# A change to a kernel

A Trainium2 kernel in Tile. Each change is traced through the code before it is run; then its result is given, and at the end why.

## The inputs

From the reference program:

~~~python
D_MODEL = 1024
BATCH = 1
SEQ = 512
DEPTH = 1
PLE_DIM = 256
MIX_WIDTH = D_MODEL
ATTN_WIDTH = MIX_WIDTH // 2
SGU_WIDTH = MIX_WIDTH - ATTN_WIDTH
HEAD_DIM = 64
N_ATTN_HEADS = ATTN_WIDTH // HEAD_DIM
N_SGU_GROUPS = 4
SGU_GROUP_DIM = SGU_WIDTH // N_SGU_GROUPS
SGU_CHUNK = 128
DILATION_PAIRS = ((128, 1), (512, 4), (2048, 16))
QBLK = 128
D_FF = ((8 * D_MODEL + 3 * 256 - 1) // (3 * 256)) * 256
PROJ_COLS = 3 * ATTN_WIDTH + 2 * SGU_WIDTH
EPS = 1e-6
NEG = -1e30
DEPTH_2 = 2
N_MIXERS = 2
N_A_LAYERS = (DEPTH_2 + 1) // 2
N_B_LAYERS = DEPTH_2 // 2
Q_BLOCK = 128
SB_HEADS = 16
SB_HEAD_DIM = D_MODEL // SB_HEADS
DSA_HEADS = 16
DSA_LATENT = 128
DSA_V_DIM = D_MODEL // DSA_HEADS
IDX_HEADS = 8
IDX_DIM = 64
TOPK_MAX = 256
DSA_IN = DSA_HEADS * DSA_LATENT + DSA_LATENT + IDX_HEADS * IDX_DIM + IDX_DIM + IDX_HEADS
NUM_BUCKETS = 32
MAX_DISTANCE = 128
FFN_DIM = 2816
CONV_W = 3
RMS_EPS = 1e-6
NEG_2 = -1e30
_drawn_inputs = setup_inputs
def setup_inputs(seed=0):
    out = dict(first_inputs(seed))
    for name, value in second_inputs(seed + 1).items():
        if name != "x":
            out[name + "_2"] = value
    return out
def setup_inputs(seed=0):
    import zlib
    import numpy as np
    out = dict(_drawn_inputs(seed))
    spreads = {}
    factors = {'sgu_ln_g': 3.478,
     'sgu_ln_b': 6.822,
     'b_pe_gate': 8.0,
     'ada_b_2': 6.372,
     'norm_mix_2': 6.356,
     'norm_ffn_2': 4.896,
     'dsa_q_norm_2': 8.0,
     'dsa_k_norm_2': 8.0,
     'rel_bias_2': 5.067,
     'ffn_conv_b_2': 8.0}
    for name, (base, spread) in spreads.items():
        noise = np.random.default_rng([zlib.crc32(name.encode()), seed]).standard_normal(out[name].shape)
        drawn = base * np.exp(spread * noise) if base else spread * noise
        out[name] = __import__('jax').numpy.asarray(drawn.astype(out[name].dtype))
    for name, factor in factors.items():
        out[name] = (out[name] * factor).astype(out[name].dtype)
    return out
~~~

## The kernel

This version passes the check below. Parts that the changes do not touch are left out, as marked.

~~~python
import math
from contextlib import ExitStack
import concourse.bass as bass
import concourse.tile as tile
from concourse import mybir
F32 = mybir.dt.float32
F32R = mybir.dt.float32r
BF16 = mybir.dt.bfloat16
AF = mybir.ActivationFunctionType
ALU = mybir.AluOpType
PSUM = bass.MemoryType.PSUM
P = 128
S = 512
NB = S // P
D = 1024
KD = D // P
DFF = 2816
KF = DFF // P
EPS = 1e-6
NEG = -1e30
SENT = -3.0e38
TOPK = 128
AH, SBH, DH, IH = 8, 16, 16, 8
UNIT = 1024
BANKS = {"mm": 3, "sc": 2, "po": 1}
COLS = {}
# ... lines 27 to 36 left out
NCOLS = _n
def t5_buckets():
    out = []
    for n in range(S):
        if n < 16:
            out.append(n)
        else:
            v = 16 + int(math.log(n / 16) / math.log(128 / 16) * 16)
            out.append(min(v, 31))
    return out
class K:
    def __init__(self, tc, a, stop=99):
        self.tc, self.nc, self.a, self.stop = tc, tc.nc, a, stop
        self.n = 0
        self.turn = 0
        self.last = None
    def t(self, pool, shape, dt=F32, tag="t", bufs=None):
        self.n += 1
        return pool.tile(list(shape), dt, name=f"{tag}_{self.n}", tag=tag, bufs=bufs)
    def order(self, on):
        self.last = [] if on else None
    def queue(self, ins):
        if self.last is not None:
            for before in self.last:
                self.tc.add_manual_dep(ins.ins, before.ins.name,
                                       mybir.DependencyInfo(mybir.DependencyClass.NoSync, mybir.DependencyReason.DATA),
                                       reason="issue order")
            self.last = [ins]
    def matmul(self, *args, **kw):
        self.queue(self.nc.tensor.matmul(*args, **kw))
    def transpose(self, *args):
        self.queue(self.nc.tensor.transpose(*args))
    def unit(self, src, widths=(512, 512), eng=None):
        nc = self.nc
        n = sum(widths)
        raw = self.t(self.wp, [P, UNIT], F32, "raw", bufs=4)
        nc.sync.dma_start(raw[:, :n], src[:, :n])
        out, c = [], 0
        for w in widths:
            hi = self.t(self.wp, [P, 512], F32R, "whi", bufs=7)
            lo = self.t(self.wp, [P, 512], F32R, "wlo", bufs=7)
            nc.scalar.copy(hi[:, :w], raw[:, c:c + w])
            (eng or nc.vector).tensor_sub(lo[:, :w], raw[:, c:c + w], hi[:, :w].bitcast(F32))
            out.append((hi, lo))
            c += w
        return out
    def mm3(self, out, wh, wl, xh, xl, start, stop):
        mm = self.matmul
        mm(out, wl, xh, start=start, stop=False)
        mm(out, wh, xh, start=False, stop=False)
        mm(out, wh, xl, start=False, stop=stop)
# ... lines 88 to 102 left out
    def slabs(self, pss, parts, xs, m=P, per=4, ks=None, n=None):
        for _ in self.slab_steps(pss, parts, xs, m, per, ks, n):
            pass
    def slab_steps(self, pss, parts, xs, m=P, per=4, ks=None, n=None):
        n = n or len(xs)
        pause = False
        for k in range(n) if ks is None else ks:
            xh, xl = xs[k]
            s = slice(k % per * m, k % per * m + m)
            for ps, w in zip(pss, parts):
                if pause:
                    yield
                pause = True
                hi, lo = w[k // per]
                self.mm3(ps, hi[:, s], lo[:, s], xh, xl, k == 0, k == n - 1)
    def tokmajor(self, pss, srcs, xs):
        for _ in self.tok_steps(pss, srcs, xs):
            pass
    def tok_steps(self, pss, srcs, xs):
        w = []
        for k in range(KD):
            xh, xl = xs(k) if callable(xs) else xs[k]
            if k % 2 == 0:
                w = self.unit(srcs[k // 2])
            hi, lo = w[k % 2]
            for tb in range(NB):
                ts = slice(tb * P, (tb + 1) * P)
                self.mm3(pss[tb], xh[:, ts], xl[:, ts], hi, lo, k == 0, k == KD - 1)
                if (k, tb) != (KD - 1, NB - 1):
                    yield
    def bank(self, tag):
        return self.t(self.pp, [P, S], F32, tag, bufs=BANKS[tag])
    def any_ps(self):
        self.turn = (self.turn + 1) % 5
        return self.bank("sc" if self.turn > 2 else "mm")
    def mm_ps(self):
        return self.bank("mm")
    def sc_ps(self):
        return self.bank("sc")
    def tr_ps(self):
        return self.t(self.pp, [P, 2, S], F32, "tt", bufs=1)[:, 0, :]
    def four(self):
        return [self.bank("mm"), self.bank("mm"), self.bank("mm"), self.bank("po")]
    def add_square(self, acc, src, pool=None, tag="acc", eng=None):
        if acc is None:
            return self.square(src, self.t(pool or self.sp, [P, S], F32, tag, bufs=1))
        (eng or self.nc.gpsimd).tensor_add(acc, acc, self.square(src))
        return acc
    def square(self, src, out=None):
        sq = self.t(self.sp, [P, S], F32, "sq", bufs=2) if out is None else out
        self.nc.scalar.activation(sq, src, AF.Square)
        return sq
    def rsqrt(self, x, tag="rc", bufs=3, scale=1.0, pool=None):
# ... lines 156 to 162 left out
        for k in range(3):
            z = self.t(pool or self.sp, [P, n], F32, tag, bufs=bufs) if k == 2 else y
            nc.vector.tensor_mul(t, y, y)
            nc.vector.scalar_tensor_tensor(t, t, -0.5, x, op0=ALU.mult, op1=ALU.mult)
# ... lines 167 to 170 left out
    def stats(self, src, ones, out=None):
        rc = self.norm_cols(src, ones)
        return rc, self.norm_rows(rc, out)
    def norm_cols(self, src, ones):
        nc = self.nc
        pc = self.tr_ps()
        for tb in range(NB):
            self.matmul(pc[:, tb:tb + 1], src[:, tb * P:(tb + 1) * P], ones[:, 0:1], start=True, stop=True)
        ms = self.t(self.sp, [P, NB], F32, "ms", bufs=2)
        nc.vector.tensor_scalar(ms, pc[:, :NB], EPS, None, op0=ALU.add)
        rc = self.t(self.sp, [P, NB], F32, "rc", bufs=3)
        nc.gpsimd.tensor_tensor(rc, ms, self.mhalf[:, :NB], op=ALU.pow)
        return rc
    def norm_rows(self, rc, out=None):
# ... lines 185 to 191 left out
        if out == "bc":
            R = self.t(self.cp, [P, D], F32, "bc", bufs=1)[:, :S]
        else:
            R = self.t(self.sp, [P, S], F32, "R", bufs=1) if out is None else out
        nc.vector.tensor_copy(R, pb)
        return R
    def split(self, src, i, kind="h", pool=None):
        pool = pool or self.xp
        hi = self.t(pool, [P, S], F32R, f"{kind}h{i}", bufs=1)
        lo = self.t(pool, [P, S], F32R, f"{kind}l{i}", bufs=1)
        self.nc.scalar.copy(hi, src)
        self.nc.vector.tensor_sub(lo, src, hi.bitcast(F32))
        return hi, lo
    def split_scaled(self, src, col, i, kind="h", pool=None):
        pool = pool or self.xp
        tags = (f"hl{2 * i}", f"hl{2 * i + 1}") if kind == "hl" else (f"{kind}h{i}", f"{kind}l{i}")
        hi, lo = (self.t(pool, [P, S], F32R, tag, bufs=1) for tag in tags)
        self.nc.scalar.activation(hi, src, AF.Copy, scale=col)
        self.nc.vector.scalar_tensor_tensor(lo, src, col, hi.bitcast(F32), op0=ALU.mult, op1=ALU.subtract)
        return hi, lo
    def col(self, name, i=0):
        c = COLS[name] + i
        return self.consts[:, c:c + 1]
    def build(self):
        tc, nc, a = self.tc, self.nc, self.a
        with ExitStack() as ctx:
            cp = ctx.enter_context(tc.tile_pool(name="const", bufs=1))
            self.wp = ctx.enter_context(tc.tile_pool(name="w", bufs=1))
            self.xp = ctx.enter_context(tc.tile_pool(name="x", bufs=1))
            self.sp = ctx.enter_context(tc.tile_pool(name="small", bufs=1))
            self.dp = ctx.enter_context(tc.tile_pool(name="dram", bufs=1, space=bass.MemoryType.DRAM))
            self.pp = ctx.enter_context(tc.tile_pool(name="banks", bufs=1, space=PSUM))
            self.cp = cp
            X = [self.t(self.xp, [P, S], F32, f"X{k}") for k in range(KD)]
# ... lines 226 to 245 left out
            self.c_row = self.dp.tile([1, D], F32, name="c_row", tag="c_row")
# ... lines 247 to 251 left out
            X, M, R = self.mixer_a(X)
# ... lines 253 to 270 left out
    def dump(self, X):
        for k in range(KD):
            self.nc.sync.dma_start(self.a["out"][:, k], X[k])
    def mixer_a(self, X):
        tc, nc, a = self.tc, self.nc, self.a
        xs = []
        def take(k):
            if k:
                nc.sync.dma_start(X[k], a["x"][:, k])
            xs.append(self.split_scaled(X[k], self.col("ln_pre_mix", k), k))
            return xs[k]
        with ExitStack() as ctx:
            mp = ctx.enter_context(tc.tile_pool(name="mixa", bufs=1))
            gctx = ctx.enter_context(ExitStack())
            pm2 = gctx.enter_context(tc.tile_pool(name="gate", bufs=1))
# ... lines 286 to 294 left out
            V = []
# ... lines 296 to 326 left out
            RB = self.t(pm2, [P, 4, P], F32, "RB")
# ... lines 328 to 353 left out
            at = ctx.enter_context(tc.tile_pool(name="atta", bufs=1))
# ... lines 355 to 357 left out
            def project(i, j):
                ps = self.mm_ps()
                yield from self.slab_steps([ps], [self.unit(w0[12 + 2 * i + j])], xs)
                if j == 0:
                    self.stack_q(qs[i % 2], ps, -0.125, R0)
                else:
                    ks[i] = self.stack_k(at, ps, R0)
            bias = {}
            def block(h, qb):
                if qb == 0:
                    bias[h] = self.t(at, [P, S], F32, "Bt", bufs=1)
                    nc.vector.scalar_tensor_tensor(bias[h], dist, 2.0 ** (-8.0 * (h + 1.0) / AH), base, op0=ALU.mult, op1=ALU.add)
                L = (qb + 1) * P
                ps = self.sc_ps()
                self.stacked(ps, qs[h // 2 % 2], ks[h // 2], h % 2, qb)
                sb = self.t(at, [P, S], F32, "sb", bufs=2)
                nm = self.t(at, [P, 1], F32, "nm", bufs=3)
                nc.vector.tensor_tensor_reduce(sb[:, :L], ps[:, :L], bias[h][:, S - L:], scale=1.0,
                                               scalar=3.0e38, op0=ALU.add, op1=ALU.min, accum_out=nm)
                return self.softmax(at, sb, nm, L, -1.0)
            def av(i, A):
                o, tr, mul = self.av(at, A, lambda kb, h: V[kb][:, (2 * i + h) * 64:(2 * i + h + 1) * 64], nc.scalar.copy)
                def end():
                    if i < 2:
                        ms[i] = self.split_scaled(o, self.col("attn_out_norm", i), i, "m", mp)
                    else:
                        ms[i] = self.split_scaled(o, self.col("attn_out_norm", i), i, "hl")
                    aacc[0] = self.add_square(aacc[0], o)
                return tr, mul, end
# ... lines 387 to 418 left out
            for n in range(8):
                if n < 3:
                    ps = pss[n]
                else:
                    ps = self.mm_ps()
                    self.slabs([ps], [self.unit(a["w_out"][n][:, :512], (512,))], ms[:4])
                m = self.t(at, [P, S], F32, "sb", bufs=2)
                nc.vector.tensor_mul(m, ps, Ra)
                nc.vector.tensor_add(M[n], M[n], m)
                macc = self.add_square(macc, M[n], eng=nc.vector if n == 7 else None)
                if n:
                    nc.scalar.mul(M[n - 1], M[n - 1], self.col("ln_post_mix", n - 1))
            nc.scalar.mul(M[7], M[7], self.col("ln_post_mix", 7))
        _, R = self.stats(macc, self.ones1k, out="bc")
        return X, M, R
    def attend(self, pairs, block, av, filler, budget, ahead=0):
        A = None
        self.order(True)
        for _ in range(ahead):
            next(filler, None)
        for i in range(-1, pairs):
# ... lines 440 to 451 left out
            if i >= 0:
                mul(NB - 1)
                end()
            A = nxt
        for _ in filler:
            pass
        self.order(False)
    def stack_q(self, out, src, scale, R=None):
        nc = self.nc
        if R is not None:
            f = self.t(self.sp, [P, S], F32, "sq", bufs=2)
            nc.vector.scalar_tensor_tensor(f, src, scale, R, op0=ALU.mult, op1=ALU.mult)
            src, scale = f, 1.0
        for h in range(2):
            hs, other = slice(h * 64, h * 64 + 64), slice(64 - h * 64, 128 - h * 64)
            nc.scalar.activation(out[hs, h, :], src[hs], AF.Copy, scale=scale)
            nc.vector.scalar_tensor_tensor(out[other, h, :], src[hs], scale, out[hs, h, :].bitcast(F32),
                                           op0=ALU.mult, op1=ALU.subtract)
    def stack_k(self, pool, src, R=None):
        nc = self.nc
        k = self.t(pool, [P, 2, 2, S], F32R, "k", bufs=2)
        if R is not None:
            f = self.t(self.sp, [P, S], F32, "sq", bufs=2)
            nc.vector.tensor_mul(f, src, R)
            src = f
        for h in range(2):
            hs, other = slice(h * 64, h * 64 + 64), slice(64 - h * 64, 128 - h * 64)
            nc.scalar.copy(k[hs, h, 0, :], src[hs])
            nc.vector.tensor_sub(k[hs, h, 1, :], src[hs], k[hs, h, 0, :].bitcast(F32))
            nc.sync.dma_start(k[other, h].bitcast(F32), k[hs, h].bitcast(F32))
        return k
    def stacked(self, ps, q, k, h, qb, stop=True):
        n = max((qb + 1) * P, 256)
        for j in (1, 0):
            self.matmul(ps[:, :n], q[:, h, qb * P:(qb + 1) * P], k[:, h % k.shape[1], j, :n], start=j == 1, stop=stop and j == 0)
    def post(self, X, M, R, k):
        self.nc.vector.tensor_mul(M[k], M[k], R)
        self.nc.vector.tensor_add(X[k], X[k], M[k])
    def dilated_bias(self, pool, keep):
        nc = self.nc
        dist = self.t(keep, [P, S], F32, "dist")
        nc.gpsimd.iota(dist, pattern=[[-1, S]], base=S - P, channel_multiplier=1, allow_small_or_imprecise_dtypes=True)
        cnt = self.t(pool, [P, S], F32, "cnt")
        nc.vector.memset(cnt, 0.0)
        nc.vector.tensor_scalar(cnt, dist, 128.0, None, op0=ALU.is_le)
        for r in (4, 16):
            eq = self.t(pool, [P, S], F32, "eq", bufs=1)
            di = self.t(pool, [P, S], mybir.dt.int32, "di", bufs=1)
            nc.gpsimd.iota(di, pattern=[[-1, S]], base=S, channel_multiplier=1)
            nc.vector.tensor_single_scalar(di, di, r - 1, op=ALU.bitwise_and)
            nc.vector.tensor_copy(eq, di)
            nc.vector.tensor_scalar(eq, eq, 0.0, None, op0=ALU.is_equal)
            nc.vector.tensor_add(cnt, cnt, eq)
        base = self.t(keep, [P, S], F32, "lbase")
        t2 = self.t(pool, [P, S], F32, "lt2")
        nc.vector.tensor_scalar(base, cnt, 0.0, 1e30, op0=ALU.is_equal, op1=ALU.mult)
        for c in (2, 3):
            nc.vector.tensor_scalar(t2, cnt, float(c), -math.log(c), op0=ALU.is_equal, op1=ALU.mult)
            nc.vector.tensor_add(base, base, t2)
        nc.gpsimd.affine_select(base, base, pattern=[[-1, S]], compare_op=ALU.is_ge, fill=1e30,
                                base=S - P, channel_multiplier=1)
        return dist, base
    def softmax(self, pool, sb, nm, L, sign):
        nc = self.nc
        e = self.t(pool, [P, L], F32, f"A{L}", bufs=4)
        den = self.t(pool, [P, 1], F32, "den", bufs=3)
        nc.scalar.activation(e, sb[:, :L], AF.Exp, bias=nm, scale=sign, accum_out=den)
        rd = self.t(pool, [P, 1], F32, "rd", bufs=2)
        nc.vector.reciprocal(rd, den)
        nc.vector.tensor_scalar(e, e, rd, None, op0=ALU.mult)
        return e
    def av(self, pool, A, V, copy):
        nc = self.nc
        out, at = self.bank("po"), {}
        def tr(kb):
            n = S - kb * P
            pt = self.t(self.pp, [P, 2, S], F32, "tt", bufs=1)
            for h in range(2):
                for qb in range(kb, NB):
                    self.transpose(pt[:, h, (qb - kb) * P:(qb - kb + 1) * P], A[h][qb][:, kb * P:(kb + 1) * P], self.ident)
            at[kb] = self.t(pool, [P, 2, S], F32, "AT", bufs=2)
            if copy is None:
                nc.vector.tensor_copy(at[kb][:, 0, :n], pt[:, 0, :n])
                nc.scalar.copy(at[kb][:, 1, :n], pt[:, 1, :n])
            else:
                copy(at[kb][:, :, :n], pt[:, :, :n])
        def mul(kb):
            for h in range(2):
                self.matmul(out[h * 64:h * 64 + 64, kb * P:], V(kb, h), at[kb][:, h, :S - kb * P], start=kb == 0, stop=kb == NB - 1)
        return out, tr, mul
    def ffn_a(self, X, M, R):
        tc, nc, a = self.tc, self.nc, self.a
        acc, xs = None, []
        with tc.tile_pool(name="ffn", bufs=1) as fp:
            ps = self.four()
            w = self.units([a["w_gate_up"][i] for i in range(4)])
            for k in range(KD):
                self.post(X, M, R, k)
                xs.append(self.split_scaled(X[k], self.col("ln_pre_ffn", k), k))
            self.slabs(ps, w, xs)
            for k in range(KD):
                acc = self.add_square(acc, X[k])
            _, R = self.stats(acc, self.ones1k)
            self.ada = self.ada_steps(0)
            hs = []
            for n in range(KF):
                if n > 1:
                    for j in range(2):
                        ps.append(self.any_ps())
                        self.slabs(ps[-1:], [self.unit(a["w_gate_up"][2 * n + j])], xs)
                        self.step()
                pg, pu = ps[:2]
                ps = ps[2:]
                g = self.t(fp, [P, S], F32, "g", bufs=2)
                nc.vector.tensor_mul(g, pg, R)
                nc.scalar.activation(g, g, AF.Silu)
                u = self.t(fp, [P, S], F32, "u", bufs=2)
                nc.vector.tensor_mul(u, pu, R)
                nc.gpsimd.tensor_mul(g, g, u)
                hs.append(self.split(g, n, "H", fp))
            es = []
            for k in range(2):
                e = self.t(self.sp, [P, S], F32, "sq", bufs=2)
                nc.scalar.dma_start(e, a["p"][:, k])
                hi = self.t(fp, [P, S], F32R, "g", bufs=2)
                lo = self.t(fp, [P, S], F32R, "u", bufs=2)
                nc.scalar.copy(hi, e)
                nc.vector.tensor_sub(lo, e, hi.bitcast(F32))
                es.append((hi, lo))
            M, macc = [], None
            for n in range(8):
                ps = self.down(a["w_down"][n], hs)
                macc = self.add_square(macc, ps, eng=nc.vector if n == 7 else None)
                M.append(self.t(self.xp, [P, S], F32, f"hh{n}", bufs=1))
                nc.scalar.mul(M[n], ps, self.col("ln_post_ffn", n))
                self.step(2)
            _, R = self.stats(macc, self.ones1k, out="psum")
            E = []
            for n in range(8):
                if n % 4 == 0:
                    w = self.unit(a["w_pe_proj"][n // 4], (512, 512))
                ps = self.bank("sc" if n % 2 else "mm")
                hi, lo = w[n % 4 // 2]
                c = n % 2 * 256
                self.slabs([ps], [[(hi[:, c:], lo[:, c:])]], es)
                e = self.t(fp, [P, S], F32, f"Hh{n}", bufs=1)
                nc.scalar.copy(e, ps)
                E.append(e)
            ps = self.four()
            w = self.units([a["w_pe_gate"][i] for i in range(4)])
            xs = []
            for k in range(KD):
                self.post(X, M, R, k)
                xs.append(self.split(X[k], 8 + k, "H", fp))
            if self.stop == 2:
                return "stop"
            self.begin()
            for n in range(8):
                if n == 0:
                    self.slabs(ps, w, xs)
                elif n > 3:
                    ps = [self.mm_ps()]
                    self.slabs(ps, [self.unit(a["w_pe_gate"][n])], xs)
                g = self.t(fp, [P, S], F32, "g", bufs=2)
                nc.scalar.activation(g, ps.pop(0), AF.Sigmoid, bias=self.col("b_pe_gate", n))
                nc.vector.tensor_mul(g, g, E[n])
                nc.vector.tensor_add(X[n], X[n], g)
                self.finish(X, n, 0)
                self.step()
    def down(self, src, hs):
        ps = self.any_ps()
        w = self.unit(src[:, :1024]) + self.unit(src[:, 1024:2048]) + self.unit(src[:, 2048:], (512, 256))
        self.slabs([ps], [w], hs)
        return ps
    def broadcast_row(self, src):
        cb = self.t(self.cp, [P, D], F32, "bc", bufs=1)
        self.nc.sync.dma_start(cb, src)
        return cb
    def step(self, n=1):
        for _ in range(n):
            next(self.ada, None)
    def dots(self, jobs):
        nc, raw = self.nc, None
        for i, (src, row, out) in enumerate(jobs):
            raw = self.t(self.wp, [P, D], F32, "ada", bufs=1)
            nc.sync.dma_start(raw, src)
            yield
            self.tc.keep_in_program_order(
                nc.vector.tensor_tensor_reduce(raw, raw, row, scale=1.0, scalar=0.0, op0=ALU.mult, op1=ALU.add, accum_out=out))
    def ada_steps(self, l):
        nc, a = self.nc, self.a
        cb = self.broadcast_row(bass.AP(tensor=self.c_row.tensor, offset=self.c_row.offset, ap=[[0, P], [1, D]]))
        mod = self.mod[l]
        yield from self.dots([(a["ada_w"][l, f], cb, mod[:, f:f + 1]) for f in range(48)])
        c = COLS[f"ada_b{l}"]
        nc.vector.tensor_add(mod, mod, self.consts[:, c:c + 48])
        for j, norm in enumerate(("norm_mix", "norm_ffn")):
            c = COLS[f"{norm}{l}"]
            nc.vector.scalar_tensor_tensor(self.A[2 * l + j], mod[:, 24 * j + 8:24 * j + 16], 1.0, self.consts[:, c:c + KD],
                                           op0=ALU.add, op1=ALU.mult)
        pt = self.tr_ps()
        self.transpose(pt[:48, :P], mod, self.ident)
        rows = self.t(self.sp, [P, S], F32, "sq", bufs=2)[:48, :P]
        nc.scalar.copy(rows, pt[:48, :P])
        flat = self.dp.tile([48, P], F32, name=f"mods{l}", tag=f"mods{l}")
        nc.sync.dma_start(flat, rows)
        for j in range(2):
            b = 2 * l + j
            sh = self.broadcast_row(bass.AP(tensor=flat.tensor, offset=flat.offset + 24 * j * P, ap=[[0, P], [1, D]]))
            yield from self.dots([(a["w_first"][b, i], sh, self.bsh[b][:, i:i + 1]) for i in range(4)])
    def begin(self):
        self.acc, self.xd = None, []
    def finish(self, X, n, b):
        self.xd.append(self.split_scaled(X[n], self.A[b][:, n:n + 1], n))
        self.acc = self.add_square(self.acc, X[n])
    def residual(self, X, n, ps, l, gate, b):
        self.nc.vector.scalar_tensor_tensor(X[n], ps, self.mod[l][:, gate * 8 + n:gate * 8 + n + 1], X[n],
                                            op0=ALU.mult, op1=ALU.add)
        if b < 4:
            self.finish(X, n, b)
        else:
            self.nc.sync.dma_start(self.a["out"][:, n], X[n])
    def enter(self, X, b, ws):
        nc = self.nc
        pss = [self.bank("mm"), self.bank("mm"), self.bank("sc"), self.bank("po")]
        w = self.units(ws)
        self.slabs(pss, w, self.xd, ks=range(0, 2))
        rc = self.norm_cols(self.acc, self.ones1k)
        self.slabs(pss, w, self.xd, ks=range(2, 4))
        R = self.norm_rows(rc)
        self.slabs(pss, w, self.xd, ks=range(4, KD))
        def slab(i, out=None, raw=False):
            u = self.t(self.sp, [P, S], F32, "sq", bufs=2) if out is None else out
            nc.vector.tensor_mul(u, pss[i], R)
            if raw:
                return u, self.bsh[b][:, i:i + 1]
            nc.scalar.activation(u, u, AF.Identity, bias=self.bsh[b][:, i:i + 1])
            return u
        mod, sh = self.mod[b // 2], 24 * (b % 2)
        def operand(pool, tag):
            xs = []
            for k in range(KD):
                hi = self.t(self.xp, [P, S], F32R, f"hh{k}", bufs=1)
                lo = self.t(self.xp, [P, S], F32R, f"hl{k}", bufs=1)
                f = self.t(pool, [P, S], F32, tag(k), bufs=1)
                (nc.gpsimd if k % 4 else nc.vector).tensor_mul(f, X[k], R)
                nc.vector.tensor_scalar(f, f, self.A[b][:, k:k + 1], mod[:, sh + k:sh + k + 1], op0=ALU.mult, op1=ALU.add)
                nc.scalar.copy(hi, f)
                nc.vector.tensor_sub(lo, f, hi.bitcast(F32))
                xs.append((hi, lo))
            return xs
        return slab, operand
    def project(self, X, src, ms, l, gate, b):
        state = {}
        def start(k):
            if not state:
                state.update(ps=[self.mm_ps() for _ in range(3)], w=self.units([src[i] for i in range(3)]), k=0)
            for j in range(state["k"], k):
                yield from self.slab_steps(state["ps"], state["w"], ms, ks=[j], n=KD)
                yield
            state["k"] = k
        def fourth(k):
            state["ps"].append(self.sc_ps())
            state["w"].append(self.unit(src[3]))
            yield from self.slab_steps(state["ps"][3:], state["w"][3:], ms, ks=range(k), n=KD)
            yield
        def rest():
            self.begin()
            ps, w = state["ps"], state["w"]
            self.slabs(ps, w, ms, ks=range(state["k"], KD))
            for n in range(KD):
                if not ps:
                    ps = [self.mm_ps()]
                    self.slabs(ps, [self.unit(src[n])], ms)
                self.residual(X, n, ps.pop(0), l, gate, b)
        return start, fourth, rest
    def mixer_sb(self, X):
        tc, nc, a = self.tc, self.nc, self.a
        with tc.tile_pool(name="sb", bufs=1) as mp:
            w = a["sb_w_in"]
            slab, operand = self.enter(X, 0, [w[8 + i] for i in range(4)])
            identb = self.t(mp, [P, P], BF16, "identb")
            nc.vector.tensor_copy(identb, self.ident)
            dmask = self.t(mp, [P, S], F32, "keep", bufs=2)[:, :P]
            nc.vector.memset(dmask, 0.0)
            nc.gpsimd.affine_select(dmask, dmask, pattern=[[-1, P]], compare_op=ALU.is_gt, fill=NEG, base=0, channel_multiplier=1)
            dmaskb = self.t(mp, [P, P], BF16, "dmaskb")
            nc.vector.tensor_copy(dmaskb, dmask)
            zero = self.t(mp, [P, 1], F32, "zero")
            nc.vector.memset(zero, 0.0)
            V = [self.t(mp, [P, 1024], F32, f"v{tb}") for tb in range(NB)]
            qs, ks = [self.t(mp, [P, 2, S], F32R, f"qs{b}") for b in range(2)], {}
            def take(i, j, src):
                if j == 0:
                    self.stack_q(qs[i % 2], src, 0.125)
                else:
                    ks[i] = self.stack_k(mp, src)
            xs = operand(mp, lambda k: f"mh{k}" if k < 6 else f"ml{k - 6}")
            for i in range(2):
                for j in range(2):
                    take(i, j, slab(2 * i + j))
            def values(half, pv):
                yield from self.tok_steps(pv, [w[4 * half + i] for i in range(4)], xs)
                for tb in range(NB):
                    nc.scalar.copy(V[tb][:, half * 512:(half + 1) * 512], pv[tb])
            ms = []
            def block(h, qb):
                L = (qb + 1) * P
                ps = self.sc_ps()
                self.stacked(ps, qs[h // 2 % 2], ks[h // 2], h % 2, qb, False)
                self.matmul(ps[:, L - P:L], identb, dmaskb, start=False, stop=True)
                keep = self.t(mp, [P, S], F32, "keep", bufs=2)
                nc.scalar.activation(keep[:, :L], ps[:, :L], AF.Sigmoid, scale=-1.0)
                beta = self.t(mp, [P, L], F32, f"A{L}", bufs=4)
                nc.scalar.activation(beta, ps[:, :L], AF.Sigmoid)
                nc.vector.tensor_tensor_scan(keep[:, :L][:, ::-1], keep[:, :L][:, ::-1], zero.to_broadcast([P, L]), 1.0,
                                             op0=ALU.mult, op1=ALU.add)
                nc.gpsimd.tensor_mul(beta[:, :L - 1], beta[:, :L - 1], keep[:, 1:L])
                return beta
            def av(i, A):
                o, tr, mul = self.av(mp, A, lambda kb, h: V[kb][:, (2 * i + h) * 64:(2 * i + h + 1) * 64], None if i == 7 else nc.vector.tensor_copy)
                def end():
                    if i < 6:
                        ms.append(self.split(o, i, "m", mp))
                        return
                    m = self.t(mp, [P, 2, 2, S], F32R, "k", bufs=2)
                    nc.scalar.copy(m[:, 0, 0, :], o)
                    nc.vector.tensor_sub(m[:, 0, 1, :], o, m[:, 0, 0, :].bitcast(F32))
                    ms.append((m[:, 0, 0, :], m[:, 0, 1, :]))
                return tr, mul, end
            def filler():
                tt = self.t(self.pp, [P, 2, S], F32, "tt", bufs=1)
                yield from values(1, [tt[:, 0, :], tt[:, 1, :], self.bank("po"), self.mm_ps()])
                yield
                for i in range(2, 8):
                    for j in (1, 0):
                        pq = self.mm_ps()
                        yield from self.slab_steps([pq], [self.unit(w[8 + 2 * i + j])], xs)
                        take(i, j, pq)
                        yield
                yield from start(KD - 1)
                yield from fourth(KD - 1)
            for _ in values(0, [self.mm_ps(), self.mm_ps(), self.mm_ps(), self.sc_ps()]):
                pass
            start, fourth, rest = self.project(X, a["sb_w_out"], ms, 0, 2, 1)
            self.attend(SBH // 2, block, av, filler(), (38, 16, 16, 16, 16, 16, 10, 12, 16))
            rest()
    def ffn_conv(self, X, l):
        tc, nc, a = self.tc, self.nc, self.a
        with tc.tile_pool(name="ffn", bufs=1) as fp:
            w = a["ffn_w_up"][l]
            cc = self.t(fp, [P, 4, 44], F32, "conv")
            nc.sync.dma_start(cc, a["conv"][l])
            slab, operand = self.enter(X, 2 * l + 1, [w[i] for i in range(4)])
            xs = operand(fp, lambda k: f"Hh{14 + k}")
            if l == 0:
                self.ada = self.ada_steps(1)
            hs = []
            for n in range(KF):
                ys = []
                for j in range(2):
                    if n < 2:
                        ps = slab(2 * n + j)
                    else:
                        ps = self.any_ps()
                        self.slabs([ps], [self.unit(w[2 * n + j])], xs)
                        self.step(1 + j * (n % 2))
                    f = j * KF + n
                    y = self.t(fp, [P, S], F32, "gu"[j], bufs=2)
                    tap = [cc[:, t, f:f + 1] for t in range(3)]
                    nc.scalar.activation(y, ps, AF.Identity, bias=cc[:, 3, f:f + 1], scale=tap[2])
                    for d in (1, 2):
                        nc.vector.scalar_tensor_tensor(y[:, d:], ps[:, :S - d], tap[2 - d], y[:, d:], op0=ALU.mult, op1=ALU.add)
                    ys.append(y)
                g, u = ys
                nc.scalar.activation(g, g, AF.Silu)
                nc.gpsimd.tensor_mul(g, g, u)
                hs.append(self.split(g, n, "H", fp))
            self.begin()
            for n in range(8):
                ps = self.down(a["ffn_w_down"][l, n], hs)
                self.step()
                self.residual(X, n, ps, l, 5, 2 * l + 2)
    def mixer_dsa(self, X):
        tc, nc, a = self.tc, self.nc, self.a
        with ExitStack() as ctx:
            Tw = self.Tw
            mp = ctx.enter_context(tc.tile_pool(name="dsa", bufs=1))
            w = a["dsa_w_in"]
            slab, operand = self.enter(X, 2, [w[i] for i in range(4)])
            xs = operand(mp, lambda k: f"q{8 + k}")
            lat = slab(0, self.t(mp, [P, S], F32, "q13"))
            def index_query(i, u, bias):
                q = self.t(mp, [P, 2, S], F32R, f"v{i}")
                for h in range(2):
                    hs, other = slice(h * 64, h * 64 + 64), slice(64 - h * 64, 128 - h * 64)
                    nc.scalar.activation(q[hs, h, :], u[hs], AF.Identity, bias=bias[hs])
                    nc.vector.scalar_tensor_tensor(q[other, h, :], u[hs], bias[hs], q[hs, h, :].bitcast(F32),
                                                   op0=ALU.add, op1=ALU.subtract)
                return q
            qi = [index_query(i, *slab(1 + i, raw=True)) for i in range(3)]
            pq = self.mm_ps()
            self.slabs([pq], [self.unit(w[4])], xs)
            q = self.t(mp, [P, 2, S], F32R, "v3")
            self.stack_q(q, pq, 1.0)
            qi.append(q)
            pk = self.mm_ps()
            self.slabs([pk[:72]], [self.unit(w[5], (288, 288))], xs, m=72)
            ki = self.t(mp, [P, 1, 2, S], F32R, "AT", bufs=2)
            for h in range(2):
                hs = slice(h * 64, h * 64 + 64)
                nc.scalar.copy(ki[hs, 0, 0, :], pk[0:64])
                if h == 0:
                    nc.vector.tensor_sub(ki[hs, 0, 1, :], pk[0:64], ki[hs, 0, 0, :].bitcast(F32))
                else:
                    nc.scalar.copy(ki[hs, 0, 1, :], ki[0:64, 0, 1, :].bitcast(F32))
            wiT = self.t(mp, [P, S], F32, "Th", bufs=2)[:IH]
            nc.scalar.mul(wiT, pk[64:72], IH ** -0.5)
            pw = self.tr_ps()
            for qb in range(NB):
                self.transpose(pw[:, qb * IH:(qb + 1) * IH], wiT[:, qb * P:(qb + 1) * P], self.ident[:IH, :IH])
            wi = self.t(mp, [P, NB, IH], F32, "wi")
            nc.vector.tensor_copy(wi, pw[:, :NB * IH].rearrange("p (b h) -> p b h", b=NB))
            work = [None] * NB
            for qb in range(1, NB):
                L = (qb + 1) * P
                isc = self.t(mp, [P, L], F32, f"isc{qb}")
                for h in range(IH):
                    ps = self.sc_ps()
                    self.stacked(ps, qi[h // 2], ki, h % 2, qb)
                    r = self.t(mp, [P, S], F32, "sb", bufs=2)
                    nc.scalar.activation(r[:, :L], ps[:, :L], AF.Relu)
                    if h == 0:
                        nc.vector.tensor_scalar(isc[:, :L], r[:, :L], wi[:, qb, 0:1], None, op0=ALU.mult)
                    else:
                        nc.vector.scalar_tensor_tensor(isc[:, :L], r[:, :L], wi[:, qb, h:h + 1], isc[:, :L],
                                                       op0=ALU.mult, op1=ALU.add)
                nc.gpsimd.affine_select(isc[:, L - P:L], isc[:, L - P:L], pattern=[[-1, P]], compare_op=ALU.is_ge,
                                        fill=NEG, base=0, channel_multiplier=1)
                work[qb] = isc
            def rounds(n):
                for _ in range(n):
                    for qb in range(1, NB):
                        L = (qb + 1) * P
                        m8 = self.t(mp, [P, 8], F32, "m8", bufs=8)
                        nc.vector.max(m8, work[qb][:, :L])
                        nc.vector.match_replace(work[qb][:, :L], m8, work[qb][:, :L], SENT)
            ones32 = self.t(mp, [P, 32], F32, "ones32")
            nc.vector.memset(ones32, 1.0 / DH / 8)
            Q, rq = [], []
            def query(h, n):
                pq = self.mm_ps()
                yield from self.slab_steps([pq], [self.unit(w[6 + h], eng=nc.gpsimd)], xs)
                q = self.t(mp, [P, S], F32, f"q{h}")
                nc.scalar.copy(q, pq)
                Q.append(q)
                rounds(n)
            def norms(h):
                rows = self.t(self.sp, [P, S], F32, "R", bufs=1)
                for j in range(4):
                    sq = self.square(Q[h - 3 + j])
                    yield
                    pn, js = self.sc_ps(), slice(j * 32, (j + 1) * 32)
                    self.matmul(pn[js], ones32, sq, start=True, stop=True)
                    nc.scalar.copy(rows[js], pn[js])
                yield
                yield
                pt = self.sc_ps()
                for qb in range(NB):
                    self.transpose(pt[:, qb * P:(qb + 1) * P], rows[:, qb * P:(qb + 1) * P], self.ident)
                ms_ = self.t(mp, [P, NB, 4], F32, "qms", bufs=2)
                nc.vector.tensor_scalar(ms_, pt.rearrange("p (b j r) -> p b j r", b=NB, j=4)[:, :, :, 0], EPS, None, op0=ALU.add)
                r_ = self.rsqrt(ms_.rearrange("p b j -> p (b j)"), f"rq{h // 4}", 1, 128.0 ** -0.5, mp)
                rq.append(r_.rearrange("p (b j) -> p b j", b=NB))
            for h in range(4):
                for _ in query(h, 2):
                    pass
            for _ in norms(3):
                pass
            Rk = self.t(mp, [P, S], F32, "bm", bufs=2)
            self.stats(self.square(lat), self.ones128, out=Rk)
            gg = self.t(mp, [P, 1], F32, "gg")
            nc.vector.tensor_mul(gg, self.col("dsa_q_norm"), self.col("dsa_k_norm"))
            kn = self.t(mp, [P, S], F32, "kn")
            nc.vector.scalar_tensor_tensor(kn, lat, gg, Rk, op0=ALU.mult, op1=ALU.mult)
            lh = self.t(mp, [P, S], F32R, "q14")
            ll = self.t(mp, [P, S], F32R, "q15")
            nc.scalar.copy(lh, lat)
            nc.vector.tensor_sub(ll, lat, lh.bitcast(F32))
            wu = self.unit(a["dsa_w_uv"])
            V = [self.t(mp, [P, 1024], F32, f"v{tb}") for tb in range(NB)]
            for half in range(2):
                for tb in range(NB):
                    ts = slice(tb * P, (tb + 1) * P)
                    ps = self.mm_ps()
                    self.mm3(ps, lh[:, ts], ll[:, ts], wu[half][0], wu[half][1], True, True)
                    nc.scalar.copy(V[tb][:, half * 512:(half + 1) * 512], ps)
            for h in range(4, 8):
                for _ in query(h, 2):
                    pass
            for _ in norms(7):
                pass
            pick = [None] * NB
            for qb in range(NB):
                L = (qb + 1) * P
                if qb == 0:
                    pk_ = self.t(mp, [P, L], F32, "pick0")
                    nc.vector.memset(pk_, 0.0)
                else:
                    pk_ = work[qb]
                    nc.vector.tensor_scalar(pk_[:, :L], work[qb][:, :L], SENT, NEG, op0=ALU.not_equal, op1=ALU.mult)
                nc.gpsimd.affine_select(pk_[:, L - P:L], pk_[:, L - P:L], pattern=[[-1, P]], compare_op=ALU.is_ge,
                                        fill=NEG, base=0, channel_multiplier=1)
                pick[qb] = pk_
            ms = []
            Ts = {}
            def block(h, qb):
                if qb == 0:
                    Ts[h] = self.t(mp, [P, S], F32, "Th", bufs=2)
                    nc.sync.dma_start(Ts[h], bass.AP(tensor=Tw.tensor, offset=Tw.offset + h * 1024, ap=[[1, P], [1, S]]))
                L = (qb + 1) * P
                ps = self.sc_ps()
                self.matmul(ps[:, :L], Q[h][:, qb * P:(qb + 1) * P], kn[:, :L], start=True, stop=True)
                bm = self.t(mp, [P, S], F32, "bm", bufs=2)
                nc.gpsimd.tensor_add(bm[:, :L], Ts[h][:, :L][:, ::-1], pick[qb][:, :L])
                sb = self.t(mp, [P, S], F32, "sb", bufs=2)
                nc.vector.scalar_tensor_tensor(sb[:, :L], ps[:, :L], rq[h // 4][:, qb, h % 4:h % 4 + 1], bm[:, :L],
                                               op0=ALU.mult, op1=ALU.add)
                nm = self.t(mp, [P, 1], F32, "nm", bufs=4)
                nc.vector.tensor_reduce(nm, sb[:, :L], axis=mybir.AxisListType.X, op=ALU.max, negate=True)
                return self.softmax(mp, sb, nm, L, 1.0)
            def av(i, A):
                o, tr, mul = self.av(mp, A, lambda kb, h: V[kb][:, (2 * i + h) * 64:(2 * i + h + 1) * 64], nc.scalar.copy)
                def end():
                    hi = self.t(mp, [P, S], F32R, f"q{2 * i}")
                    lo = self.t(mp, [P, S], F32R, f"q{2 * i + 1}")
                    nc.scalar.copy(hi, o)
                    nc.vector.tensor_sub(lo, o, hi.bitcast(F32))
                    ms.append((hi, lo))
                return tr, mul, end
            def filler():
                norm = iter(())
                for h in range(8, 16):
                    for _ in query(h, 0):
                        yield
                        next(norm, None)
                    yield
                    if h in (11, 15):
                        norm = norms(h)
                for _ in start(KD - 1):
                    yield
                    next(norm, None)
                yield from fourth(KD - 1)
            start, fourth, rest = self.project(X, a["dsa_w_out"], ms, 1, 2, 3)
            self.attend(DH // 2, block, av, filler(), (14, 12, 12, 10, 12, 12, 5, 5, 12))
            rest()
    def rel_bias(self, pool):
        nc, a = self.nc, self.a
        rb = self.t(self.cp, [DH, 32], F32, "rb")
        nc.gpsimd.dma_start(rb, a["rel_bias"])
        row = self.t(pool, [P, 2, S], F32, "AT", bufs=2).rearrange("p a b -> p (a b)")[:DH]
        b = t5_buckets()
        runs = []
        for x in range(1024):
            v = b[min(max(x - P + 1, 0), S - 1)]
            if runs and runs[-1][0] == v:
                runs[-1][2] = x + 1
            else:
                runs.append([v, x, x + 1])
        for v, x0, x1 in runs:
            nc.gpsimd.tensor_copy(row[:, x0:x1], rb[:, v:v + 1].to_broadcast([DH, x1 - x0]))
        self.Tw = self.dp.tile([DH, 1024], F32, name="Tw", tag="Tw")
        nc.gpsimd.dma_start(self.Tw, row)
def lay_out(i):
    import numpy as np
    def c(x):
        return np.ascontiguousarray(x)
    def fm(w):
        k, n = w.shape
        return c(w.reshape(k // P, P, n // P, P).transpose(2, 1, 0, 3).reshape(n // P, P, k))
    def tm(w):
        m = w.shape[1] // 512
        return c(w.reshape(4, 2, P, m, 512).transpose(3, 0, 2, 1, 4).reshape(4 * m, P, 1024))
    def pairs(a, b):
        return c(np.stack([fm(a), fm(b)], 1).reshape(-1, P, a.shape[0]))
    def cols(v):
        return v.reshape(-1, P).T
# ... lines 1039 to 1069 left out
    for l in range(2):
        if l == 0:
            first += [sb[:, x:x + P] for x in (0, 1024, P, 1024 + P)]
        else:
            first += [ds[:, 2048 + x:2048 + x + P] for x in (0, P, 2 * P, 3 * P)]
        first += [up[l][:, x:x + P] for x in (0, DFF, P, DFF + P)]
# ... lines 1076 to 1082 left out
    o["conv"] = c(np.concatenate([i["ffn_conv_w_2"], i["ffn_conv_b_2"][:, None]], 1).reshape(2, 4, 44, P).transpose(0, 3, 1, 2))
    o["consts"] = c(np.concatenate([cols(parts[n] if n in parts else i[n]) for n in COLS], 1))
    return o
def kernel(_stop=99, **inputs):
# ... lines 1087 to 1091 left out
    for name, v in lay_out(inputs).items():
        arrays[f"in_{name}"] = v
        args[name] = nc.dram_tensor(f"in_{name}", v.shape, mybir.dt.from_np(v.dtype), kind="ExternalInput").ap()
    args["out"] = nc.dram_tensor("out_x", (P, KD, S), F32, kind="ExternalOutput").ap()
# ... lines 1096 to 1101 left out
~~~

## The check

Each version is built for the chip and then run in the instruction-level simulator with its race detector on. The run must end, and the outputs must be finite and agree with the reference within bounds. A version can fail by a data race, a semaphore race, a deadlock, NaN or inf, wrong values, a read of memory that it has not written, or a refusal by the build. The simulator fills memory that was never written with NaN and refuses most reads of bytes that still belong to an earlier tile. Tile gives a tile its slot at its first write; tiles of one tag take their slots in the order in which the code first writes them, while other ready work may be reordered; a deadlock over slots is found when the kernel is built.

## Change 1, to the kernel above

~~~diff
--- before.py
+++ after.py
@@ -649,6 +649,8 @@
             c = COLS[f"{norm}{l}"]
             nc.vector.scalar_tensor_tensor(self.A[2 * l + j], mod[:, 24 * j + 8:24 * j + 16], 1.0, self.consts[:, c:c + KD],
                                            op0=ALU.add, op1=ALU.mult)
+        for _ in range(3):
+            yield
         pt = self.tr_ps()
         self.transpose(pt[:48, :P], mod, self.ident)
         rows = self.t(self.sp, [P, S], F32, "sq", bufs=2)[:48, :P]
@@ -815,7 +817,7 @@
                     else:
                         ps = self.any_ps()
                         self.slabs([ps], [self.unit(w[2 * n + j])], xs)
-                        self.step(1 + j * (n % 2))
+                        self.step(0 if n < 5 else 1 + j)
                     f = j * KF + n
                     y = self.t(fp, [P, S], F32, "gu"[j], bufs=2)
                     tap = [cc[:, t, f:f + 1] for t in range(3)]
@@ -830,7 +832,7 @@
             self.begin()
             for n in range(8):
                 ps = self.down(a["ffn_w_down"][l, n], hs)
-                self.step()
+                self.step(2)
                 self.residual(X, n, ps, l, 5, 2 * l + 2)
     def mixer_dsa(self, X):
         tc, nc, a = self.tc, self.nc, self.a
~~~

### Trace

1. The hunks.
- Hunk 1, `ada_steps`: three `yield`s are added after the `self.A` writes and before `pt = self.tr_ps()`. Touches the step count of `self.ada`, tags "tt", "sq", "bc", "ada", `mods{l}`, `self.bsh`.
- Hunk 2, `ffn_conv` up loop: the step count becomes `0 if n < 5 else 1 + j`. Moves the writes of `mod[1]`, `A[2]`, `A[3]`.
- Hunk 3, `ffn_conv` down loop: `self.step(2)` replaces `self.step()`. Moves the same writes relative to `residual` and `finish`.

2. What each `next` emits. `dots` issues the DMA into `raw`, yields, and emits the reduce on the next call. Call 1 emits `cb` and the DMA of job 0. Call k (2 to 48) emits reduce k-2 and DMA k-1. Call 49 emits reduce 47, `tensor_add(mod, mod, ...)` and both `self.A[2 * l + j]` writes.
Before the change, call 49 ran on through the transpose to the first `w_first` DMA. The eight `w_first` jobs then ended at call 57, with `bsh[2l+1][:, 3]`.
After the change, call 49 stops at the first yield, calls 50 and 51 are empty, and call 52 emits the transpose, `flat`, `sh` and the first DMA. Calls 53 to 56 write `bsh[2l][:, 0:4]`; calls 57 to 60 write `bsh[2l+1][:, 0:4]`. The generator now needs 60 calls.

3. Layer 0, `ffn_a`, unchanged but driving the longer generator. Up loop: n = 2 to 21, two calls each, 40. Down loop: 8 × 2 = 16, total 56. Gate loop: one per n, calls 57 to 64.
Is `A[0]` written before `finish(X, n, 0)`? Call 49 falls in down trip n = 4 (calls 49, 50), before the gate loop. Are the `bsh` columns complete? `bsh[0]` ends at call 56, and `bsh[1]` ends at call 60, gate trip n = 3, ahead of `enter` in `mixer_sb`. 64 ≥ 60 closes this.

4. Tag "tt" in layer 0. Before the change call 49 held the transpose; now call 52, down trip n = 5. `pt` is read at once by `nc.scalar.copy(rows, ...)`, and `stats(..., out="psum")` comes after the loop, so no live R holds the slot. `rows` on "sq" is read only by the DMA into `flat`, in the same call, so its slot is freed without depending on later code.

5. Layer 1, `ffn_conv` with l = 0, old count. Even n gave 1 + 1 = 2, odd n gave 1 + 2 = 3. For n = 2 to 21: 10 × 2 + 10 × 3 = 50. Call 49 lay inside the up loop, and 50 + 8 = 58 covered the 57 needed.

6. New count. n = 2, 3, 4 give 0. n = 5 to 21 is 17 trips of 1 + 2 = 3, total 51. Trip n = 5 makes calls 1 to 3, n = 13 makes 25 to 27, n = 21 makes 49 (j = 0) and 50, 51 (j = 1).
The question: is `A[2]` written before its first read? That read is in down trip n = 0: `residual(X, n, ps, l, 5, 2 * l + 2)` has b = 2 < 4, so `finish` reads `self.A[2][:, 0:1]`. Call 49 at n = 21, j = 0 is traced before it, so the write precedes the read in program order and Tile draws the dependency. The margin is two calls. `residual` also reads `self.mod[0][:, 40 + n]`, finished in `ffn_a`.

7. Down loop, new count: calls 52 to 67. Trip n = 0 makes 52 and 53, n = 1 makes 54 and 55, n = 2 makes 56 and 57, n = 4 makes 60 and 61. Call 60 writes the last `bsh[3]` column. `bsh[2]` is first read in `mixer_dsa` through `slab`, `bsh[3]` in the second `ffn_conv`; both come later. Calls past the end return through `next(self.ada, None)`. With l = 1 the generator is spent, so every step is empty, and `step(0)` runs no trip.

8. Slots around call 52 in layer 1. It sits between `down` and `residual` of trip 0. `ps` is an "mm" or "sc" bank, and the transpose uses "tt", a separate tag. `begin()` reset `acc`, whose first square goes to tag "acc"; later "sq" tiles are each read by the add that follows them. Can "bc" (bufs=1) cycle? `cb` is first written at call 1 and last read at call 49; `sh` for j = 0 is written at 52 and last read at 56; the second `sh` follows at 56. `enter` calls `norm_rows(rc)` without `out`, so its R uses tag "R". Each "ada" `raw` is freed by its own reduce, one call after the DMA. Every wait points backward in program order.

9. The caller in `build` and part of `norm_rows` are left out. The diff adds no instruction, tile or operand, so space and legality stay as they were.

10. Weighing. No fault was found. The riskiest moved access is the read of `A[2]` in `finish` at down trip 0, closed by `self.step(0 if n < 5 else 1 + j)`, which totals 51 ≥ 49 before the down loop. Both generators finish (64 and 67 against 60). The version is expected to pass.

Verdict before the run: it passes the check (chance of passing: 90 in 100).

### Result

The version passed the check.

## Why change 1 passed

A near version read memory that it had not written, or went out of bounds:

~~~text
RuntimeError: Attempt to read data for sbuf tensor bsh3_26_112 (id: 31) accessed memory that's uninitialized
~~~

From that version to this one:

~~~diff
--- before.py
+++ after.py
@@ -833,5 +833,5 @@
             for n in range(8):
                 ps = self.down(a["ffn_w_down"][l, n], hs)
-                self.step()
+                self.step(2)
                 self.residual(X, n, ps, l, 5, 2 * l + 2)
     def mixer_dsa(self, X):
~~~

The rule comes from the code: `self.step` must drive `ada_steps` to its end before the `bsh` columns are read, since `dots` emits each reduce one `next` after its DMA. The three added `yield`s raise the calls needed from 57 to 60, and call 60 writes `self.bsh[3][:, 3:4]`.

In `ffn_conv` with l = 0 the up loop gives 17 × 3 = 51 calls. `self.step(2)` in the down loop adds 16, for 67 ≥ 60. That line keeps the change right. In `ffn_a` the count is 40 + 16 + 8 = 64.

The near version keeps `self.step()`: 51 + 8 = 59, one short, so the last reduce is not emitted in that loop. The second `ffn_conv` reaches `slab(3)` at n = 1, j = 1, which reads `bias=self.bsh[b][:, i:i + 1]` with b = 3, i = 3. That function makes no step before n = 5. The message names the tensor, `bsh3_26_112`, but not the column or reader; by the count column 3 is the only one still unwritten, and `slab(3)` is its only printed reader. In the original kernel `self.step()` sufficed because 50 + 8 = 58 covered 57.

A second tight place is `self.A[2]`, written at call 49 and read by `finish` in down trip 0; 51 ≥ 49 covers it, and `self.step(2)` makes calls 52 and 53 before that read. On a chip: not run.

The trace in hindsight. The forecast was right. Steps 2, 6 and 7 decided it: 60 calls needed, `A[2]` written at call 49 of 51, the last `bsh[3]` column at call 60 of 67. Two statements are false, though neither changes the verdict. Step 6 gives a margin of two calls, but `self.step(2)` stands before `residual` in down trip 0, so 53 calls precede the read of `A[2]` and the margin is four. Step 1 says hunk 3 moves the writes of `mod[1]`, `A[2]` and `A[3]`; those end at call 49 in the up loop, and hunk 3 moves the writes of `bsh[2]` and `bsh[3]`. Step 10 named the `A[2]` read as the riskiest access; the near run failed on `bsh3`, which step 7 had closed by count. Step 4 rested on left-out lines of `norm_rows` for where R with `out="psum"` lives, and steps 3 and 7 on the call order in the left-out part of `build`. The pass settles both for the build and the simulator, along with the slot questions on "tt", "sq" and "bc".

To carry over. When yields are added to a generator that other loops advance, or the step counts in those loops change, count the calls needed for each write the generator emits and compare them with the calls made before that buffer's first read, at every site that drives it.
